# A change to a kernel

A Trainium2 kernel in raw Bass. Each change is traced through the code before it is run; then its result is given, and at the end why.

## The inputs

From the reference program:

~~~python
D_MODEL = 1024
BATCH = 1
SEQ = 256
DEPTH = 1
RET_HEADS = 8
RET_DK = 64
RET_DV = 128
DN_HEADS = 8
DN_DK = 128
DN_DV = 128
CHUNK = 128
SHORT_CONV = 4
FFN_CONV = 3
D_FF = 2816
ROPE_BASE = 10000.0
EPS = 1e-6
GN_EPS = 1e-5
RET_QK = RET_HEADS * RET_DK
RET_V = RET_HEADS * RET_DV
DN_QK = DN_HEADS * DN_DK
DN_V = DN_HEADS * DN_DV
SPLITS = (RET_QK, RET_QK, RET_V, RET_V, DN_QK, DN_QK, DN_V, DN_V, DN_HEADS, DN_HEADS, D_MODEL, D_MODEL)
D_IN = sum(SPLITS)
DN_CONV_CH = 2 * DN_QK + DN_V
DEPTH_2 = 2
N_META = 16
N_MIXERS = 2
EXPAND = 2
D_INNER = EXPAND * D_MODEL
RMS_EPS = 1e-6
N_RWKV_LAYERS = (DEPTH_2 + 1) // 2
N_MLA_LAYERS = DEPTH_2 // 2
RWKV_HEAD = 64
RWKV_HEADS = D_INNER // RWKV_HEAD
DECAY_LORA = 64
AAA_LORA = 64
RWKV_WIDTHS = (D_INNER, D_INNER, D_INNER, D_INNER, DECAY_LORA, AAA_LORA)
N_LERP = len(RWKV_WIDTHS)
RWKV_IN = sum(RWKV_WIDTHS)
GN_EPS_2 = 64e-5
MLA_HEADS = 16
QK_NOPE = 128
QK_ROPE = 64
V_HEAD = 128
Q_LORA = 512
KV_LORA = 256
Q_BLOCK = 128
def setup_inputs(seed=0):
    out = dict(first_inputs(seed))
    for name, value in second_inputs(seed + 1).items():
        if name != "x":
            out[name + "_2"] = value
    return out
def setup_inputs(seed=0):
    import zlib
    import numpy as np
    out = dict(_drawn_inputs(seed))
    spreads = {}
    factors = {'ffn_conv_b': 3.617,
     'rwkv_k_k_2': 3.21,
     'rwkv_ln_w_2': 2.977,
     'mla_q_norm_2': 5.043,
     'mla_kv_norm_2': 3.786,
     'rwkv_ln_b_2': 3.705}
    for name, (base, spread) in spreads.items():
        noise = np.random.default_rng([zlib.crc32(name.encode()), seed]).standard_normal(out[name].shape)
        drawn = base * np.exp(spread * noise) if base else spread * noise
        out[name] = __import__('jax').numpy.asarray(drawn.astype(out[name].dtype))
    for name, factor in factors.items():
        out[name] = (out[name] * factor).astype(out[name].dtype)
    return out
~~~

## The kernel

This version passes the check below. Parts that the changes do not touch are left out, as marked.

~~~python
from contextlib import ExitStack
import numpy as np
import concourse.bass as bass
from concourse import mybir
F32 = mybir.dt.float32
F32R = mybir.dt.float32r
ALU = mybir.AluOpType
ACT = mybir.ActivationFunctionType
AX_X = mybir.AxisListType.X
P = 128
D = 1024
DT = D // P
T1 = 256
META = 16
# ... lines 15 to 17 left out
DFF = 2816
FT = DFF // P
# ... lines 20 to 25 left out
AH = 16
LEVELS = 7
EPS = 1e-6
GN_EPS = 1e-5
GN_EPS_2 = 64e-5
DECAY_C = float(np.exp(-0.5))
SCALE_A = float(192 ** -0.5)
# ... lines 33 to 38 stand in the diff
UB = 8
HALVES = 3
SLOTS = 6
HALF_RING = (84, 123)
GATES_FIRST = 10
GATES_WHOLE = 4
SPLITS = (512, 512, 1024, 1024, 1024, 1024, 1024, 1024, 8, 8, 1024, 1024)
# ... lines 46 to 49 left out
def weight_order():
# ... lines 51 to 68 left out
    for m in range(FT):
        order += outs("w_up", 0, [m], DT) + outs("w_up", DFF, [m], DT)
    order += outs("w_down", 0, range(8), FT)
# ... lines 72 to 149 left out
VECTORS = [("g_mix", 8), ("ret_norm_g", 8), ("dn_conv_w", 96), ("dn_norm_g", 1), ("g_ffn", 8),
           ("ffn_conv_w", 132), ("ffn_conv_b", 44), ("g_final", 8), ("norm_pre_2", 16), ("norm_post_2", 16),
# ... lines 152 to 221 left out
def build(nc, xT, metaT, wstream, vecs, consts, decays, wdbda, wlora, outT):
    ctx = ExitStack()
    with ctx:
# ... lines 225 to 227 left out
        def S(name):
            if name not in sems:
                sems[name] = ctx.enter_context(nc.semaphore(name))
            return sems[name]
# ... lines 232 to 238 left out
        rs = sb("rs", [P, T2])
# ... lines 240 to 244 left out
        with ExitStack() as over_arena:
# ... lines 246 to 248 left out
            w_lo1 = part("w_lo1", [P, HALVES, UB * P])
            part("up_to_cols", [P, AT_COLS - AT_SCORES - HALVES * UB * P], F32)
            in_lo = part("in_lo", [P, DT, T1])
            w_hi1 = part("w_hi1", [P, HALVES, UB * P])
        with ExitStack() as over_arena:
            part("arena_start", [P, FFN_END], F32)
            w_hi2, w_lo2 = part("w_hi2", [P, HALVES, UB * P]), part("w_lo2", [P, HALVES, UB * P])
            u_hi, u_lo = part("u_hi", [P, DT, T1]), part("u_lo", [P, DT, T1])
            prod_hi, prod_lo = part("prod_hi", [P, FT, T1]), part("prod_lo", [P, FT, T1])
        with ExitStack() as over_arena:
            part("arena_start2", [P, MLA_END], F32)
            w_hi3, w_lo3 = part("w_hi3", [P, HALVES, UB * P]), part("w_lo3", [P, HALVES, UB * P])
# ... lines 261 to 263 left out
        with ExitStack() as over_arena:
# ... lines 265 to 267 left out
            w_hi_rw = part("w_hi_rw", [P, HALVES, UB * P])
            part("up_to_xg_lo", [P, XG_LO - W_HI_RW - HALVES * UB * P], F32)
# ... lines 270 to 273 left out
        def area(at, *dims, of=None):
            n = int(np.prod(dims))
            assert at + n <= ARENA, (at, n)
            v = (arena if of is None else of)[:, at:at + n]
            if len(dims) == 2:
                v = v.rearrange("p (a b) -> p a b", a=dims[0])
            elif len(dims) == 3:
                v = v.rearrange("p (a b c) -> p a b c", a=dims[0], b=dims[1])
            elif len(dims) == 4:
                v = v.rearrange("p (a b c d) -> p a b c d", a=dims[0], b=dims[1], c=dims[2])
            taken[0] = at + n
            return v
        raw = area(0, 24, T1 + 3)
        dz, gr, gd = area(0, 8, T1), area(2048, 8, T1), area(4096, 8, T1)
# ... lines 288 to 302 left out
        decay_parts = [area(AT_SCORES + HALVES * UB * P, 3, T1), area(AT_COLS + DT * T1 + HALVES * UB * P, 2, T1),
# ... lines 304 to 320 left out
        kbg = area(taken[0], 2, P)
        kdec = area(taken[0], 2, P)
        eg = area(taken[0], 2, P)
        qd = area(taken[0], 2, P)
        w1T = area(6216 + 6144 + 2048 * 4, 2, P)
        vn0 = area(taken[0], 2, P)
# ... lines 327 to 332 stand in the diff
        xs = area(0, 3, DT, T2)
        dx = [sq[:, t, :] for t in range(6)] + [area(7 * DT * T2 + t * T2, T2) for t in range(2)]
        xs_wa = [area(2 * DT * T2, DT, T2), area(5 * DT * T2, DT, T2)]
        gin = area(6 * DT * T2, 2, 5, T2)
        mids, fcol = area(taken[0], 2), area(taken[0], 3, 2)
        mu1 = area(taken[0], 6 * DT)
        assert taken[0] <= W_HI_RW
        yo = area(W_HI_RW + HALVES * UB * P, PAIRS, T2)
# ... lines 341 to 356 left out
        sqr, sdn = rs[:, :], sd[:, :]
# ... lines 358 to 402 left out
        def V(name, t, rows_=P):
            return vec[0:rows_, VOFF[name] + t:VOFF[name] + t + 1]
# ... lines 405 to 419 left out
        def over(ap, n):
            r, c = ap.shape
            return ap.unsqueeze(1).to_broadcast([r, n, c])
        def out_bank(t):
            return bank[1 - t if t < 2 else t]
        block = ctx.enter_context(nc.Block())
        outputs = gemm_sizes()
        starts = np.cumsum([0] + outputs)
        assert starts[-1] == NBLOCKS, (starts[-1], NBLOCKS)
        last_reader = [int(np.searchsorted(starts, min((c + 1) * CB, NBLOCKS), side="left")) for c in range(NCHUNKS)]
# ... lines 430 to 439 stand in the diff
        assert rw_block % CB == 0 and HALF_RING[0] * CB > rw_block and rw_end % 2 == 0
        head_block = NBLOCKS - 8 * IT - sum([4 * (hd % 2 == 0) + 4 + 2 + DT for hd in range(AH)])
        unit_start += list(range(head_block, NBLOCKS - 8 * IT, UB))
        assert head_block % CB == 0 and ffn_end % 2 == 0
        unit_at = {b: i for i, b in enumerate(unit_start)}
# ... lines 445 to 451 stand in the diff
        def unit_used(i):
            if end_of_unit[i] is not None:
                return S("proj_done"), end_of_unit[i]
            return S("unit_used"), sum(1 for n in range(i + 1) if end_of_unit[n] is None)
        end_of_unit = [ends_output(i) for i in range(len(unit_start))]
        def ring_at(b):
# ... lines 458 to 460 left out
        def unit(i):
            at = ring_at(unit_start[i])
            whole = ring[:, at:at + UB * P]
            if ffn_end <= i < rw_end:
                return whole, w_hi_rw[:, i % HALVES, :], ring_lo[:, at:at + UB * P], unit_start[i] // CB
            hi, lo = (w_hi1, w_lo1) if i < first_units else (w_hi2, w_lo2) if i < ffn_end else (w_hi3, w_lo3)
            return whole, hi[:, i % HALVES, :], lo[:, i % HALVES, :], unit_start[i] // CB
# ... lines 468 to 473 left out
        def _(sp):
# ... lines 475 to 478 left out
            for c in range(NCHUNKS):
# ... lines 480 to 482 left out
                if last is not None and last * CB in unit_at and not ffn_end <= unit_at[last * CB] < rw_end:
                    sp.wait_ge(S("w_lo_even"), unit_at[last * CB] // 2 + 1)
                    sp.wait_ge(S("w_lo_odd"), unit_at[last * CB] // 2 + 1)
                elif last is not None:
                    sp.wait_ge(S("proj_done"), last_reader[last])
                sp.dma_start(ring[:, SLOT[c] * CB * P:(SLOT[c] + 1) * CB * P], wstream[c])\
                  .then_inc(loaded[SLOT[c]], 16)
                if c in (16, 384 // CB + SLOTS):
# ... lines 491 to 494 left out
                    else:
                        sp.wait_ge(S("proj_done"), 44)
# ... lines 497 to 505 left out
        def _(pe):
# ... lines 507 to 509 left out
            def weights(width=1):
                b = blk[0]
                c = b // CB
                if c > seen[0]:
                    seen[0] = c
                    wait_loaded(pe, c)
                at = ring_at(b)
                blk[0] += width
                return ring[:, at:at + width * P]
            def free_bank():
                if pn[0] >= 2:
                    pe.wait_ge(S("proj_taken"), pn[0] - 1)
                b = bank[pn[0] % 2]
                pn[0] += 1
                return b
            def project(rhs, kt, T, signal=None, base=0):
                b = free_bank()
                for k in range(kt):
                    if signal is not None:
                        pe.wait_ge(S(signal), base + k + 1)
                    ins = nc.tensor.matmul(b[:, 0:T], weights(), rhs(k), start=k == 0, stop=k == kt - 1)
                ins.then_inc(S("proj_done"), 1)
            def project_split(x_hi, x_lo, kt, signal=None, base=0, T=T1):
                b = free_bank()
                for k in range(kt):
                    j = (blk[0] - unit_start[0]) % UB
                    i = unit_at[blk[0] - j]
                    if j == 0:
                        pe.wait_ge(S(("w_lo_even", "w_lo_odd")[i % 2]), i // 2 + 1)
                    blk[0] += 1
                    if signal is not None:
                        pe.wait_ge(S(signal), base + k + 1)
                    hi, lo = [x[:, j * P:(j + 1) * P] for x in unit(i)[1:3]]
                    nc.tensor.matmul(b[:, 0:T], hi, x_hi[:, k, :], start=k == 0, stop=False)
                    nc.tensor.matmul(b[:, 0:T], hi, x_lo[:, k, :], start=False, stop=False)
                    ins = nc.tensor.matmul(b[:, 0:T], lo, x_hi[:, k, :], start=False, stop=k == kt - 1)
                    if j == UB - 1 and k != kt - 1:
                        ins.then_inc(S("unit_used"), 1)
                ins.then_inc(S("proj_done"), 1)
            def project_tokens(lhs, kt, spans):
                b0 = blk[0]
                for t, (a, n) in enumerate(spans):
                    blk[0] = b0
                    b = free_bank()
                    for k in range(kt):
                        ins = nc.tensor.matmul(b[0:n, :], lhs(k)[:, a:a + n], weights(4), start=k == 0, stop=k == kt - 1)
                    ins.then_inc(S("proj_done"), 1)
            squares = [0]
            def sum_tile(t, nt, T, slot=0):
                squares[0] += 1
                pe.wait_ge(S("norm_sq"), squares[0])
                ins = nc.tensor.matmul(bank[2][:, 0:T], C("ones"), sq[:, slot + t, 0:T], start=t == 0, stop=t == nt - 1)
                if t == nt - 1:
                    ins.then_inc(S("norm_sum"), 1)
            def norm(nt, T, slot=0):
                for t in range(nt):
                    sum_tile(t, nt, T, slot)
            def project_and_sum(rhs, kt, T, signal=None):
                for m in range(DT + 2):
                    if m < DT:
                        project(rhs, kt, T, None if m else signal)
                    if m >= 2:
                        sum_tile(m - 2, DT, T)
# ... lines 573 to 575 left out
            for m in range(8):
                project_split(in_hi, in_lo, DT, None if m else "u_lo_ready")
# ... lines 578 to 584 left out
            for _m in range(24):
                project_split(in_hi, in_lo, DT)
# ... lines 587 to 592 left out
            for _m in range(8):
                project_split(in_hi, in_lo, DT)
# ... lines 595 to 605 left out
            def ret_fill(slot):
                while ret_filled[0] < ret_fill_end(slot):
                    k = ret_filled[0] % DT
                    if k == 0:
                        ret_current[0] = free_bank()
                    ins = nc.tensor.matmul(ret_current[0][:, 0:T1], weights(), uT(k), start=k == 0, stop=k == DT - 1)
                    if k == DT - 1:
                        ins.then_inc(S("proj_done"), 1)
# ... lines 614 to 652 left out
            def dn_fill(upto):
                while dn_filled[0] < upto:
                    j, k = divmod(dn_filled[0], DT)
                    if k == 0:
                        if j == 8:
                            pe.wait_ge(S("ret_gated"), 1)
                        dn_current[0] = free_bank()
                    x = u[:, k, 0:T1] if j < 8 else ro[:, k, :]
                    ins = nc.tensor.matmul(dn_current[0][:, 0:T1], weights(), x, start=k == 0, stop=k == DT - 1)
                    if k == DT - 1:
                        ins.then_inc(S("proj_done"), 1)
# ... lines 664 to 753 left out
            first_two = [free_bank(), free_bank()]
            for ks in (range(6), range(6, DT)):
                if ks[0] == 6:
                    pe.wait_ge(S("dn_gated"), 4)
                for m in range(2):
                    for k in ks:
                        ins = nc.tensor.matmul(first_two[m][:, 0:T1], weights(), conv[:, 16 + k, :], start=k == 0, stop=k == DT - 1)
                    if ks[0] == 6:
# ... lines 762 to 770 stand in the diff
            nc.tensor.matmul(bank[2][:, 0:T1], C("ones"), sq[:, 0, 0:T1], start=True, stop=False)
            nc.tensor.matmul(bank[3][:, 0:T2], C("ones"), sqw[:, 0, :], start=True, stop=False)
            squares[0] += 2 * DT
            pe.wait_ge(S("norm_sq"), squares[0])
            nc.tensor.matmul(bank[2][:, 0:T1], C("ones"), sq[:, DT - 1, 0:T1], start=False, stop=True)
            pe.wait_ge(S("norm_mix"), 2)
            nc.tensor.matmul(bank[3][:, 0:T2], C("ones"), sqw[:, DT - 1, :], start=False, stop=True).then_inc(S("norm_sum"), 1)
            first_two = [free_bank(), free_bank()]
            for k in range(DT):
                pe.wait_ge(S("lerped"), k + 1)
                for m in range(2):
                    ins = nc.tensor.matmul(first_two[m][:, 0:T2], weights(), xg[:, k, :], start=k == 0, stop=k == DT - 1)
                    if k == DT - 1:
                        ins.then_inc(S("proj_done"), 1)
            for g in range(2, PAIRS):
                if g == GATES_FIRST:
                    b = free_bank()
                    pe.wait_ge(S("lerped"), 3 * DT)
                    for k in range(DT):
                        w = weights()
# ... lines 791 to 793 left out
                    ins.then_inc(S("proj_done"), 1)
                if g < GATES_WHOLE:
                    project(lambda k: xg[:, k, :], DT, T2)
                else:
                    project_split(xg_hi, xg_lo, DT, "u_lo_ready" if g == GATES_WHOLE else None, 2 * DT, T=T2)
            filled = [0]
            current = [None]
            def fill(upto):
                while filled[0] < upto:
# ... lines 803 to 807 left out
                    if q == 0 and j in (R_K, R_R):
                        pe.wait_ge(S("u_lo_ready"), 3 * DT + DT * (j == R_R) + k + 1)
                    elif q == 0 and j == R_V:
                        pe.wait_ge(S("prod_split"), FT + k + 1)
                    if k == 0:
# ... lines 813 to 816 left out
                        current[0] = free_bank()
# ... lines 818 to 831 left out
                    if k == RW_OUTS[j] - 1:
                        ins.then_inc(S("proj_done"), 1)
# ... lines 834 to 836 left out
            def fill_out(n):
                for t, k, ends in out_blocks[outs_filled[0]:outs_filled[0] + n]:
# ... lines 839 to 842 left out
                    ins = nc.tensor.matmul(out_bank(t)[:, 0:T2], weights(), yo[:, k, :], start=k == 0, stop=k == IT - 1)
                    if ends:
                        ins.then_inc(S("proj_done"), 1)
# ... lines 846 to 1006 left out
            for i in range(4):
                sum_tile(i, DT, T2)
            fill_out(IT)
            for i in range(4, 6):
                sum_tile(i, DT, T2)
            fill_out(IT)
            for i in range(6, 8):
                sum_tile(i, DT, T2)
# ... lines 1015 to 1018 left out
            for m in range(2 + 1):
                project(u2, DT, T2, None if m else "u_tile", 2 * DT)
            norm(2, T2)
            for _m in range(4):
                project(u2, DT, T2)
# ... lines 1024 to 1030 left out
            def project_q(hd):
                if hd % 2 == 0:
                    project_split(cqn_hi, cqn_lo, 4, T=T2)
                    raw = pn[0]
                project_split(cqn_hi, cqn_lo, 4, T=T2)
# ... lines 1036 to 1039 left out
            def project_k(hd):
                project_split(ckvn_hi, ckvn_lo, 2, T=T2)
# ... lines 1042 to 1078 left out
            project_split(u2_hi, u2_lo, DT, T=T2)
            pe.wait_ge(S("kr_ready"), 1)
            for hd in range(AH):
# ... lines 1082 to 1088 left out
                if hd + 1 < AH:
                    project_k(hd + 1)
                    project_split(u2_hi, u2_lo, DT, T=T2)
# ... lines 1092 to 1094 left out
            project_and_sum(lambda k: om[:, k, :], IT, T2)
            assert blk[0] == NBLOCKS
        @block.scalar
        def _(act):
# ... lines 1099 to 1101 left out
            def link(ins):
                chain[0] += 1
                ins.then_inc(S("act_chain"), 1)
                act.wait_ge(S("act_chain"), chain[0])
            def take(out, func=ACT.Copy, rows_=slice(0, P), n=T1, **kw):
                i = taken_n[0]
                taken_n[0] += 1
                act.wait_ge(S("proj_done"), i + 1 + parts_done[0])
                nc.scalar.activation(out, bank[i % 2][rows_, 0:n], func, **kw).then_inc(S("proj_taken"), 1)
# ... lines 1111 to 1113 left out
            def norm_root(T, width):
                norm_n[0] += 1
                act.wait_ge(S("norm_sum"), norm_n[0])
                nc.scalar.activation(sd[:, 0:T], bank[2][:, 0:T], ACT.Sqrt, bias=eps_col(0), scale=1.0 / width)\
# ... lines 1118 to 1125 left out
            def split_hi(upto):
                while split[0] < min(upto, len(unit_start)):
                    i = split[0]
                    split[0] += 1
                    whole, hi, _, c = unit(i)
                    wait_loaded(act, c)
                    if i >= HALVES:
                        act.wait_ge(*unit_used(i - HALVES))
                    nc.scalar.activation(hi, whole, ACT.Copy).then_inc(S("w_hi_ready"), 1)
            def root_table():
                nc.scalar.activation(eps_col(3), eps_col(0), ACT.Sqrt)
            def take_for_sum(outs, base):
                root_table()
                for b in range(DT + 1):
                    if b < DT:
                        if base:
                            split_hi(down_units(b))
                        take(outs[:, b, :])
# ... lines 1144 to 1149 stand in the diff
                taken_n[0] += 1
                if b is None:
                    b = bank[i % 2]
                act.wait_ge(S("proj_done"), i + 1 + parts_done[0])
                norm_square(b[:, 0:T2], slot, T2)
                nc.scalar.activation(out, b[:, 0:T2], ACT.Copy, **kw).then_inc(S("proj_taken"), 1)
# ... lines 1156 to 1159 left out
            split_hi(1)
            for t in range(DT):
                act.wait_ge(S("u_tile"), t + 1)
                nc.scalar.activation(in_hi[:, t, :], u[:, t, 0:T1], ACT.Copy).then_inc(S("u_hi_ready"), 1)
            split_hi(HALVES)
            act.wait_ge(S("vec_loaded"), 16)
            act.wait_ge(S("con_loaded"), 16)
            for b in range(8):
                split_hi(b + HALVES)
                take(qkraw[:, b, :])
            for g in range(2):
                for t in range(2):
                    take(vtok[:, t, g * 512:(g + 1) * 512], n=512)
                if g == 0:
                    split_hi(8 + HALVES)
            def take_conv(b):
                i = taken_n[0]
                taken_n[0] += 1
                act.wait_ge(S("proj_done"), i + 1)
                nc.scalar.activation(raw[:, b, 3:], bank[i % 2][:, 0:T1], ACT.Copy)
                w = V("dn_conv_w", 72 + CONV_FROM[b // 8] + b % 8)
                nc.scalar.activation(conv[:, b, :], bank[i % 2][:, 0:T1], ACT.Copy, scale=w).then_inc(S("proj_taken"), 1)
# ... lines 1182 to 1186 left out
            for b in range(24):
                split_hi(8 + b + HALVES)
                take_conv(b)
            for b in range(8):
                split_hi(min(32 + b + HALVES, first_units))
                take(rgate[:, b, :])
                if b == 0:
                    act.wait_ge(S("dbda_done"), 1)
                    nc.scalar.activation(rows[0:8, 0, :], bank[2][0:8, 0:T1], ACT.Sigmoid)
                    nc.scalar.activation(rows[0:8, 1, :], bank[2][0:8, T1:2 * T1], ACT.Identity, bias=V("dt_bias", 0, 8))\
                        .then_inc(S("row_y"), 1)
                elif b == 3:
# ... lines 1199 to 1201 left out
                    nc.scalar.activation(sd[0:8, 0:1], V("a_log", 0, 8), ACT.Exp).then_inc(S("row_ln"), 1)
# ... lines 1203 to 1205 left out
            def ret_take(slot):
                while (ret_took[0] + 1) * DT <= ret_fill_end(slot):
                    b = ret_took[0]
                    take((dz, gr)[b // 8][:, b % 8, :])
# ... lines 1210 to 1252 left out
            def dn_take(upto):
                while (dn_took[0] + 1) * DT <= upto:
                    b = dn_took[0]
                    take((gd, u)[b // 8][:, b % 8, 0:T1])
# ... lines 1257 to 1260 left out
            def dn_tokens(g):
                act.wait_ge(S("dn_grams"), g + 1)
                for i in range(2):
                    hd = 2 * g + i
                    for c in range(2):
                        m = 2 * i + c
                        nc.scalar.activation(vb[:, m, :], bank[6][:, m * P:(m + 1) * P], ACT.Copy, scale=cols[:, 8 * c + hd:8 * c + hd + 1])
                    nc.scalar.activation(kdec[:, i, :], bank[7][:, 2 * i * P:(2 * i + 1) * P], ACT.Copy, scale=cols[:, 32 + hd:33 + hd])
                    ins = nc.scalar.activation(kbg[:, i, :], bank[7][:, (2 * i + 1) * P:(2 * i + 2) * P], ACT.Copy,
                                               scale=cols[:, 40 + hd:41 + hd])
# ... lines 1271 to 1309 left out
                nc.scalar.activation(vn1, bank[4][:, 0:256], ACT.Copy).then_inc(S("dn_v1_taken"), 1)
                dn_take(dn_fill_end(g, "v1"))
                act.wait_ge(S("dn_o"), g + 1)
                nc.scalar.activation(sq2, bank[5][:, :], ACT.Square).then_inc(S("dn_o_sq"), 1)
            dn_root(3)
            nc.scalar.activation(gr, gr, ACT.Sigmoid)
# ... lines 1316 to 1327 stand in the diff
            def take_up(m, j):
                i = taken_n[0]
                taken_n[0] += 1
                s = 2 * (m % 2) + j
                act.wait_ge(S("proj_done"), i + 1)
                nc.scalar.activation(up[:, s, 2:], bank[i % 2][:, 0:T1], ACT.Copy)
                nc.scalar.activation(upc[:, s, :], bank[i % 2][:, 0:T1], ACT.Identity, scale=V("ffn_conv_w", 2 * 44 + j * FT + m),
                                     bias=V("ffn_conv_b", j * FT + m)).then_inc(S("proj_taken"), 1)
# ... lines 1336 to 1353 stand in the diff
            for b in range(DT):
                split_hi(down_units(b))
                take(down[:, b, :])
                if b == 0:
                    nc.scalar.activation(sqw[:, :, 0:META], h[:, :, 0:META], ACT.Square)
                act.wait_ge(S("h_tile"), DT + b + 1)
                norm_square(h[:, b, META:], b, T1)
                nc.scalar.activation(sqw[:, b, META:], h[:, b, META:], ACT.Square, scale=V("g_final", b)).then_inc(S("norm_sq"), 1)
# ... lines 1362 to 1364 left out
            nc.scalar.activation(sd[:, META:], bank[3][:, META:T2], ACT.Sqrt, bias=eps_col(4), scale=1.0 / D)
            nc.scalar.activation(sd[:, 0:META], bank[3][:, 0:META], ACT.Sqrt, bias=eps_col(0), scale=1.0 / D).then_inc(S("norm_sd"), 1)
            nc.scalar.activation(sd1, bank[2][:, 0:T1], ACT.Sqrt, bias=eps_col(0), scale=1.0 / D).then_inc(S("norm_sd"), 1)
            def scale(dst, row, t):
                nc.scalar.activation(dst[:, t, :], u[:, t, :], ACT.Copy, scale=mu1[:, 8 * row + t:8 * row + t + 1])\
# ... lines 1370 to 1373 left out
            split_hi(ffn_end + 1)
            for t in range(DT + 1):
                if t < DT:
                    act.wait_ge(S("rw_u"), t + 1)
                    scale(xg, 3, t)
                if t >= 1:
                    act.wait_ge(S("lerped"), t)
                    nc.scalar.activation(xg_hi[:, t - 1, :], xg[:, t - 1, :], ACT.Copy).then_inc(S("u_hi_ready"), 1)
            split_hi(ffn_end + HALVES)
            rounded = [0]
            def round_x(n):
                for _i in range(n):
# ... lines 1386 to 1388 left out
                    nc.scalar.activation(x_hi[:, x, t, :], xs[:, x, t, :], ACT.Copy).then_inc(S("u_hi_ready"), 1)
            for g in range(PAIRS):
                if g == GATES_FIRST:
                    act.wait_ge(S("proj_done"), taken_n[0] + 1)
# ... lines 1393 to 1397 left out
                take(yo[:, g, :], ACT.Silu, n=T2)
                split_hi(ffn_end + max(HALVES, g))
# ... lines 1400 to 1402 left out
            def square_key(q):
                act.wait_ge(S("proj_taken"), taken_n[0] - (q > 0))
                nc.scalar.activation(kk2, gin[:, q % 2, 2, :], ACT.Square, scale=V("rwkv_k_k_2", q)).then_inc(S("rw_kk2"), 1)
            def take_rwkv(q, j):
# ... lines 1407 to 1411 left out
                if j == R_K:
                    if q >= 2:
                        act.wait_ge(S("rw_feats"), q - 1)
                    take(gin[:, q % 2, 2, :], n=T2)
                    if q == 0:
                        square_key(q)
                elif j in (R_W, R_A):
                    i = j - R_W
                    take(gin[:, q % 2, i, :], ACT.Tanh, n=T2, bias=half_bias[:, i * PAIRS + q:i * PAIRS + q + 1], scale=0.5)
                    if j == R_W and q > 0:
                        square_key(q)
                elif j == R_KK:
                    if q >= 1:
                        act.wait_ge(S("rw_feats"), q)
                    take(sdk, ACT.Sqrt, n=T2)
                elif j in (R_R, R_V):
                    take(gin[:, q % 2, 3 if j == R_R else 4, :], n=T2)
                else:
                    if q >= 3:
                        act.wait_ge(S("rw_pair_done"), q - 2)
                    take(bonv[:, q % 3, :], n=T2)
# ... lines 1433 to 1437 left out
            def exponentials(q):
                act.wait_ge(S("rw_cs"), q + 1)
                link(nc.scalar.activation(Wc, cs, ACT.Exp, scale=-DECAY_C))
                nc.scalar.activation(Wi, cs, ACT.Exp, scale=DECAY_C)
                nc.scalar.activation(fcol[:, q % 3], fcol[:, q % 3], ACT.Exp, scale=-DECAY_C)
                nc.scalar.activation(Wp, dd, ACT.Exp, scale=-DECAY_C).then_inc(S("rw_w"), 1)
# ... lines 1444 to 1481 left out
            def split_rw(q, j):
                split_hi(min(rw_pairs + 3 * q + {R_K: 0, R_R: 1, R_V: 2}[j] + 1, rw_end))
# ... lines 1484 to 1492 left out
            for p in range(PAIRS):
# ... lines 1494 to 1517 left out
                for i, c in enumerate((1, 2, 0)):
# ... lines 1519 to 1524 left out
                    nc.scalar.activation(tok[0:n, p % 2, c, 2, :], b[0:n, 256:384], ACT.Copy, scale=-1.0)\
# ... lines 1526 to 1559 left out
            for b, t in enumerate(OUT_ENDS + [5, 6, 7]):
                take_and_square(mo[:, t, :], b, out_bank(t), scale=V("norm_post_2", t))
# ... lines 1562 to 1594 left out
            def take_k_gate(hd):
# ... lines 1596 to 1602 left out
                act.wait_ge(S("proj_done"), i + 1 + parts_done[0])
# ... lines 1604 to 1606 left out
                nc.scalar.activation(atanh, bank[i % 2][:, 0:T2], ACT.Tanh, scale=0.5).then_inc(S("proj_taken"), 1)
# ... lines 1608 to 1633 left out
        def _(dve):
            chain = [0]
            V_ = nc.vector
            def link(ins):
                chain[0] += 1
                ins.then_inc(S("dve_chain"), 1)
                dve.wait_ge(S("dve_chain"), chain[0])
            norm_n = [0]
            def norm(outs, srcs, gains, T, signal, **kw):
                norm_n[0] += 1
                dve.wait_ge(S("norm_sd"), norm_n[0])
                link(V_.reciprocal(rs[:, 0:T], sd[:, 0:T]))
                for o, s, g in zip(outs, srcs, gains):
                    ins = V_.scalar_tensor_tensor(out=o, in0=s, scalar=g, in1=rs[:, 0:T], op0=ALU.mult, op1=ALU.mult)
# ... lines 1648 to 1653 left out
            norm([u[:, t, 0:T1] for t in range(DT)], [h[:, t, META:] for t in range(DT)],
                 [V("g_mix", t) for t in range(DT)], T1, "u_tile")
            evens = [0]
            def split_even(upto):
                while 2 * evens[0] < min(upto, len(unit_start)):
                    split_lo(dve, V_, 2 * evens[0], "w_lo_even")
                    evens[0] += 1
            both = [first_units]
            def split_both(upto):
                while both[0] < upto:
                    split_lo(dve, V_, both[0], ("w_lo_even", "w_lo_odd")[both[0] % 2])
                    both[0] += 1
            split_even(1)
            for t in range(DT):
                dve.wait_ge(S("u_tile"), t + 1)
                dve.wait_ge(S("u_hi_ready"), t + 1)
                V_.tensor_tensor(in_lo[:, t, :], u[:, t, 0:T1], in_hi[:, t, :].bitcast(F32), ALU.subtract).then_inc(S("u_lo_ready"), 1)
# ... lines 1671 to 1674 left out
            link(V_.tensor_tensor(qk, qkraw, over(cosb, 8), ALU.mult))
            for g in range(4):
                ins = V_.tensor_tensor(qkraw[:, 2 * g:2 * g + 2, :], bank[3 + g][:, :].rearrange("p (a b) -> p a b", a=2),
                                       over(sinb, 2), ALU.mult)
            link(ins)
            V_.tensor_tensor(qk, qk, qkraw, ALU.add).then_inc(S("qk_ready"), 1)
# ... lines 1681 to 1685 left out
            def rows_decay():
                dve.wait_ge(S("row_ln"), 1)
                dve.wait_ge(S("row_abs"), 1)
                link(V_.tensor_tensor(rows[0:8, 1, :], rows[0:8, 1, :], rows[0:8, 5, :], ALU.add))
                link(V_.tensor_scalar(rows[0:8, 1, :], rows[0:8, 1, :], sd[0:8, 0:1], -1.0, ALU.mult, ALU.mult))
                link(V_.memset(rows[0:8, 5, :], 1.0))
                for c in range(2):
                    t = slice(c * CH, (c + 1) * CH)
                    ins = V_.tensor_tensor_scan(rows[0:8, 2, t], rows[0:8, 5, t], rows[0:8, 1, t], 0.0, ALU.mult, ALU.add)
# ... lines 1695 to 1697 left out
            for s, first in enumerate(CONV_FROM):
# ... lines 1699 to 1701 left out
                for n, tap in enumerate((0, 1, 2)):
                    split_even(min(ahead + 2 * n + 2, first_units))
                    for b in range(8):
                        w = V("dn_conv_w", tap * 24 + first + b)
                        src, dst = raw[:, 8 * s + b, tap:tap + T1], conv[:, 8 * s + b, :]
                        ins = V_.scalar_tensor_tensor(out=dst, in0=src, scalar=w, in1=dst, op0=ALU.mult, op1=ALU.add)
# ... lines 1708 to 1712 left out
            split_even(first_units)
# ... lines 1714 to 1725 left out
            for g in range(4):
# ... lines 1727 to 1729 left out
                for i in range(2):
                    hd = 2 * g + i
                    ins = V_.scalar_tensor_tensor(out=ro[:, hd, :], in0=bank[7 - 3 * (g % 2)][:, i * T1:(i + 1) * T1],
                                                  scalar=V("ret_norm_g", hd), in1=rn[:, i * T1:(i + 1) * T1], op0=ALU.mult, op1=ALU.mult)
# ... lines 1734 to 1747 left out
            idd = over(C("ident"), 4)
# ... lines 1749 to 1753 left out
            def dn_scale(g, i):
                dve.wait_ge(S("dn_inv"), 4 * g + 4)
                V_.scalar_tensor_tensor(out=conv[:, 16 + 2 * g + i, :], in0=bank[5][:, i * T1:(i + 1) * T1], scalar=V("dn_norm_g", 0),
# ... lines 1757 to 1763 left out
            for g in range(4):
# ... lines 1765 to 1774 left out
                link(V_.tensor_tensor(Ea, Em, over(C("strict"), 4), ALU.mult))
# ... lines 1776 to 1779 left out
                link(V_.tensor_tensor(Ea, ATd, over(C("pair"), 4), ALU.mult))
                V_.tensor_tensor(first_halves(Upd[1]), by_bit1(Ea), by_bit1(over(C("ident"), 4)), ALU.add).then_inc(S("dn_step"), 1)
                for l in range(1, LEVELS):
                    dve.wait_ge(S("dn_y"), 6 * g + l)
                    V_.tensor_tensor(Wd, bank[2][:, 0:2 * P].rearrange("p (a b) -> p a b", a=2), over(pmask[:, l - 1, :], 2), ALU.mult)\
# ... lines 1785 to 1808 left out
                    elif l == 4:
                        link(V_.tensor_tensor(Em, Em, over(C("causal"), 4), ALU.mult))
# ... lines 1811 to 1816 left out
            V_.tensor_tensor(gr, gr, u[:, :, 0:T1], ALU.mult)
            dve.wait_ge(S("proj_taken"), 68 + 8)
            for b in range(8):
                dve.wait_ge(S("proj_done"), 68 + 8 + b + 1)
                V_.tensor_tensor(gd[:, b, :], gd[:, b, :], bank[b % 2][:, 0:T1], ALU.mult).then_inc(S("proj_taken"), 1)
                dve.wait_ge(S("proj_taken"), 68 + 8 + b + 1)
                V_.tensor_tensor(gr[:, b, :], gr[:, b, :], gd[:, b, :], ALU.add).then_inc(S("merged"), 1)
            def add_to_h(outs, first, base):
                for b in range(DT):
                    if base:
                        split_both(down_units(b))
                    dve.wait_ge(S("proj_taken"), first + b + 1)
                    V_.tensor_tensor(h[:, b, META:], h[:, b, META:], outs[:, b, :], ALU.add).then_inc(S("h_tile"), 1)
                    if base and 1 <= b < DT - 1:
                        dve.wait_ge(S("norm_sq"), 2 * DT + 2 * b + 2)
                        link(V_.tensor_tensor(sq[:, 0, 0:T1], sq[:, 0, 0:T1], sq[:, b, 0:T1], ALU.add))
                        link(V_.tensor_tensor(sqw[:, 0, :], sqw[:, 0, :], sqw[:, b, :], ALU.add))
# ... lines 1834 to 1840 left out
                    dve.wait_ge(S("norm_sq"), 4 * DT)
                    add_eps(DT - 1)
                else:
                    dve.wait_ge(S("h_tile"), DT)
            def add_eps(t):
                ins = V_.scalar_tensor_tensor(out=sqw[:, t, META:], in0=sq[:, t, 0:T1], scalar=float(EPS), in1=sqw[:, t, META:],
# ... lines 1847 to 1854 stand in the diff
                dve.wait_ge(S("u_tile"), DT + t + 1)
                dve.wait_ge(S("u_hi_ready"), DT + t + 1)
                V_.tensor_tensor(u_lo[:, t, :], u[:, t, 0:T1], u_hi[:, t, :].bitcast(F32), ALU.subtract).then_inc(S("u_lo_ready"), 1)
            V_.memset(up[:, :, 0:2], 0.0).then_inc(S("up_zeroed"), 1)
            def lower_prod(m):
# ... lines 1860 to 1866 stand in the diff
                    s = 2 * ((m - 1) % 2)
                    V_.tensor_tensor(prod[:, m - 1, :], prod[:, m - 1, :], upc[:, s + 1, :], ALU.mult).then_inc(S("ffn_prod"), 1)
# ... lines 1869 to 1877 stand in the diff
                            src, dst = up[:, s + j, tap:tap + T1], upc[:, s + j, :]
                            ins = V_.scalar_tensor_tensor(out=dst, in0=src, scalar=w, in1=dst, op0=ALU.mult, op1=ALU.add)
                        if tap == 0:
                            link(ins)
                    ins.then_inc(S("upc_ready"), 1)
            lower_prod(FT - 1)
            n0 = 92 + 2 * FT
# ... lines 1885 to 1887 left out
            V_.tensor_scalar(mu1, vec[:, VOFF["rwkv_mu_2"]:VOFF["rwkv_mu_2"] + 6 * DT], -1.0, 1.0, ALU.mult, ALU.add)
# ... lines 1889 to 1892 left out
            link(V_.reciprocal(rs[:, :], sd[:, :]))
            V_.tensor_tensor(u[:, :, 0:META], u[:, :, 0:META], over(rs[:, 0:META], DT), ALU.mult)
            for t in range(DT + 1):
                if t < DT:
                    V_.scalar_tensor_tensor(out=u[:, t, META:], in0=h[:, t, META:], scalar=gain2[:, t:t + 1], in1=rs[:, META:],
                                            op0=ALU.mult, op1=ALU.mult).then_inc(S("rw_u"), 1)
                if t >= 1:
                    dve.wait_ge(S("rw_scaled"), t)
                    V_.scalar_tensor_tensor(out=xg[:, t - 1, 1:], in0=u[:, t - 1, 0:T2 - 1], scalar=V("rwkv_mu_2", 3 * DT + t - 1),
                                            in1=xg[:, t - 1, 1:], op0=ALU.mult, op1=ALU.add).then_inc(S("lerped"), 1)
            def mix(dst, row, t):
                V_.scalar_tensor_tensor(out=dst[:, t, :], in0=dx[t], scalar=V("rwkv_mu_2", row * DT + t),
                                        in1=u[:, t, :], op0=ALU.mult, op1=ALU.add).then_inc(S("lerped"), 1)
            def lower_x(out, whole, hi, n):
                dve.wait_ge(S("u_hi_ready"), 2 * DT + n)
                V_.tensor_tensor(out, whole, hi.bitcast(F32), ALU.subtract).then_inc(S("u_lo_ready"), 1)
            def lower_gate_weights(i):
                split_both(ffn_end + i + 1)
# ... lines 1911 to 1914 left out
            def final_norm(t):
                dve.wait_ge(S("norm_mix"), 3)
                V_.scalar_tensor_tensor(out=h[:, t, META:], in0=h[:, t, META:], scalar=V("g_final", t), in1=sd1,
# ... lines 1918 to 1944 left out
            dve.wait_ge(S("proj_done"), n0 + DT + GATES_FIRST + 1)
# ... lines 1946 to 1954 left out
            def scale_norm(p):
                dve.wait_ge(S("rw_sd"), p + 1)
                link(V_.reciprocal(sdn, sdn))
                V_.scalar_tensor_tensor(out=sdn, in0=bank[5][:, 0:T2], scalar=V("rwkv_ln_w_2", p), in1=sdn, op0=ALU.mult, op1=ALU.mult)\
                    .then_inc(S("rw_normed"), 1)
            def finish(p):
                dve.wait_ge(S("rw_normed"), p + 1)
                link(V_.scalar_tensor_tensor(out=sdn, in0=sdn, scalar=V("rwkv_ln_b_2", p), in1=bonv[:, p % 3, :], op0=ALU.add, op1=ALU.add))
                V_.tensor_tensor(yo[:, p, :], sdn, yo[:, p, :], ALU.mult).then_inc(S("rw_pair_done"), 1)
            def chain_state(p, c):
                dve.wait_ge(S("rw_state"), 2 * p + c + 1)
                if c == 1:
                    link(V_.tensor_tensor(S0, S0, bank[5][:, 0:P], ALU.add))
# ... lines 1968 to 1971 left out
            def lower_rw(q, j):
                split_both(min(rw_pairs + 3 * q + {R_K: 0, R_R: 1, R_V: 2}[j] + 1, rw_end))
            def feats_sums(q):
                sg = gin[:, q % 2, 0, :]
                dve.wait_ge(S("proj_taken"), p0 + rw_at(q, R_A) + 1)
                link(V_.tensor_scalar(gin[:, q % 2, 0:2, :], gin[:, q % 2, 0:2, :], 0.5, 0.5, ALU.mult, ALU.add))
                link(V_.tensor_tensor_scan(cs, C("reset", T2), sg, 0.0, ALU.mult, ALU.add))
# ... lines 1979 to 1982 left out
            def feats_decay(q):
                sg = gin[:, q % 2, 0, :]
                V_.tensor_tensor(fcol[:, q % 3], cs[:, META - 1:META + CH:CH], mids, ALU.add)
                V_.tensor_tensor(dd, cs, sg, ALU.subtract).then_inc(S("rw_cs"), 1)
            def feats_gain(q):
                link(V_.tensor_scalar(kp, gin[:, q % 2, 1, :], 1.0, V("rwkv_k_a_2", q), ALU.subtract, ALU.mult))
            def feats_key(q):
                dve.wait_ge(S("proj_taken"), p0 + rw_at(q, R_K) + 1)
                link(V_.scalar_tensor_tensor(out=kp, in0=kp, scalar=1.0, in1=gin[:, q % 2, 2, :], op0=ALU.add, op1=ALU.mult))
# ... lines 1992 to 1996 left out
            def feats_bonus(q):
                dve.wait_ge(S("proj_taken"), p0 + rw_at(q, R_R) + 1)
                V_.scalar_tensor_tensor(out=tk, in0=gin[:, q % 2, 3, :], scalar=V("rwkv_r_k_2", q), in1=kp, op0=ALU.mult, op1=ALU.mult)
# ... lines 2000 to 2005 left out
            def feats_unit(q):
                a, k = gin[:, q % 2, 1, :], gin[:, q % 2, 2, :]
                link(V_.scalar_tensor_tensor(out=kkn, in0=k, scalar=V("rwkv_k_k_2", q), in1=kkn, op0=ALU.mult, op1=ALU.mult))
# ... lines 2009 to 2022 left out
            for p in range(PAIRS):
# ... lines 2024 to 2027 left out
                for i, c in enumerate((1, 2, 0)):
# ... lines 2029 to 2039 left out
                    if c == 2:
                        dve.wait_ge(S("rw_grams_taken"), 3 * p + 2)
                        V_.tensor_tensor(first_halves(Up[1]), by_bit1(GG[:, p % 2, :, 0:P]), by_bit1(over(C("ident"), 4)), ALU.add)
                dve.wait_ge(S("rw_grams_taken"), 3 * p + 3)
                V_.tensor_tensor(first_halves(U0p[1][0:META]), by_bit1(G0[0:META, p % 2, :, 0:META]),
                                 by_bit1(over(C("ident", META, META), 2)), ALU.add)\
# ... lines 2046 to 2051 left out
                for l in range(1, LEVELS):
# ... lines 2053 to 2055 left out
                    V_.tensor_tensor(Wr, bank[2][:, 0:2 * P].rearrange("p (a b) -> p a b", a=2), over(pmask[:, l - 1, :], 2), ALU.mult)\
# ... lines 2057 to 2109 left out
            def post(layer):
# ... lines 2111 to 2115 left out
                for t in range(0, DT, 2):
                    two = slice(t, t + 2)
                    link(V_.tensor_tensor(mixed[:, two, :], mixed[:, two, :], over(rs[:, :], 2), ALU.mult))
                    V_.tensor_tensor(h[:, two, :], h[:, two, :], mixed[:, two, :], ALU.add).then_inc(S("h_tile"), 2)
# ... lines 2120 to 2131 left out
            V_.tensor_tensor(kr[:, 1, :], kr[:, 1, :], kr[:, 0, :], ALU.add).then_inc(S("kr_ready"), 1)
# ... lines 2133 to 2144 left out
            def rotate_q(hd):
# ... lines 2146 to 2149 left out
                V_.tensor_tensor(q[:, 2, :], q[:, 1, :], q[:, 0, :], ALU.add).then_inc(S("qr_ready"), 1)
            def gated(hd):
                g = hin[:, hd % 2, 2, :]
                dve.wait_ge(S("proj_taken"), gate_taken[hd])
                V_.scalar_tensor_tensor(out=g, in0=atanh, scalar=1.0, in1=g, op0=ALU.add, op1=ALU.mult).then_inc(S("at_gated"), 1)
# ... lines 2155 to 2163 left out
            for hd in range(AH):
# ... lines 2165 to 2170 left out
                V_.tensor_tensor(pr2[0:META, pb, :], bank[4][0:META, 0:T2], C("amask2", T2, META), ALU.add).then_inc(S("at_masked"), 1)
# ... lines 2172 to 2191 left out
        def _(pool):
# ... lines 2193 to 2201 left out
            pool.wait_ge(S("proj_done"), 92 + 2 * FT + DT)
# ... lines 2203 to 2206 left out
            for t in range(DT):
                pool.wait_ge(S("u_hi_ready"), 5 * DT + t + 1)
                nc.gpsimd.tensor_tensor(x_lo[:, 2, t, :], xs[:, 2, t, :], x_hi[:, 2, t, :].bitcast(F32), ALU.subtract)\
                    .then_inc(S("prod_split"), 1)
                pool.wait_ge(S("prod_split"), FT + t + 1)
# ... lines 2212 to 2262 left out
~~~

## The check

Each version is built for the chip and then run in the instruction-level simulator with its race detector on. The run must end, and the outputs must be finite and agree with the reference within bounds. A version can fail by a data race, a semaphore race, a deadlock, NaN or inf, wrong values, a read of memory that it has not written, or a refusal by the build. The simulator fills memory that was never written with NaN and refuses most reads of bytes that still belong to an earlier tile.

## Change 1, to the kernel above

~~~diff
--- before.py
+++ after.py
@@ -33,6 +33,7 @@
 ARENA = 31872
 AT_QK, AT_SCORES, AT_COLS = 14408, 20552, 26104
 MLA_END = 16240
+UP_EARLY = 4
 FFN_END = 2064 + (FT + DT) * T1
 W_HI_RW, XG_LO = 15888, 25904
 CB = 16
@@ -327,6 +328,7 @@
         S1 = area(taken[0], 2, P)
         up = area(0, 4, T1 + 2)
         upc = area(1040, 4, T1)
+        hg = area(20000, DT, T1)
         prod = area(2064, FT, T1)
         down = area(taken[0], 8, T1)
         assert taken[0] == FFN_END
@@ -430,10 +432,11 @@
         unit_start = list(range(0, 64, UB)) + list(range(128, 384, UB))
         first_units = len(unit_start)
         ffn_block = int(starts[92])
-        ffn_units = (2 * FT * DT + DT * FT) // UB
-        unit_start += [ffn_block + i * UB for i in range(ffn_units)]
+        ffn_units = ((2 * FT - UP_EARLY) * DT + DT * FT) // UB
+        unit_start += [ffn_block + (UP_EARLY + i) * UB for i in range(ffn_units)]
+        up_units = first_units + 2 * FT - UP_EARLY
         ffn_end = len(unit_start)
-        rw_block = ffn_block + ffn_units * UB
+        rw_block = ffn_block + (UP_EARLY + ffn_units) * UB
         unit_start += [rw_block + i * UB for i in range(GATES_WHOLE, GATES_FIRST)]
         unit_start += [rw_block + (i + 1) * UB for i in range(GATES_FIRST, PAIRS + 3 * PAIRS)]
         rw_pairs, rw_end = ffn_end + PAIRS - GATES_WHOLE, len(unit_start)
@@ -445,7 +448,7 @@
         def head_units(block):
             return min(rw_end + (block - head_block) // UB + HALVES, len(unit_start))
         def down_units(b):
-            return min(first_units + 2 * FT + 3 + FT * (b + 1) // UB, ffn_end)
+            return min(up_units + 3 + FT * (b + 1) // UB, ffn_end)
         def ends_output(i):
             end = unit_start[i] + UB
             return int(np.searchsorted(starts, end)) if end in starts else None
@@ -762,9 +765,22 @@
                         ins.then_inc(S("proj_done"), 1)
             for _m in range(6):
                 project(lambda k: conv[:, 16 + k, :], DT, T1)
-            project_and_sum(lambda k: gr[:, k, :], DT, T1, "merged")
-            for m in range(2 * FT):
-                project_split(u_hi, u_lo, DT, None if m else "u_lo_ready", DT)
+            for m in range(DT):
+                project(lambda k: gr[:, k, :], DT, T1, None if m else "merged")
+                if m >= 2:
+                    sum_tile(m - 2, DT, T1)
+            b = free_bank()
+            for k in range(DT):
+                if k == DT - 2:
+                    sum_tile(DT - 2, DT, T1)
+                    sum_tile(DT - 1, DT, T1)
+                pe.wait_ge(S("hg_ready"), k + 1)
+                ins = nc.tensor.matmul(b[:, 0:T1], weights(), hg[:, k, :], start=k == 0, stop=k == DT - 1)
+            ins.then_inc(S("proj_done"), 1)
+            for m in range(1, UP_EARLY):
+                project(lambda k: hg[:, k, :], DT, T1)
+            for m in range(UP_EARLY, 2 * FT):
+                project_split(u_hi, u_lo, DT, "u_lo_ready" if m == UP_EARLY else None, DT)
             for m in range(DT):
                 project_split(prod_hi, prod_lo, FT, None if m else "prod_split")
             pe.wait_ge(S("norm_mix"), 1)
@@ -1144,6 +1160,9 @@
                     if b >= 1:
                         act.wait_ge(S("h_tile"), base + b)
                         norm_square(h[:, b - 1, META:], b - 1, T1)
+                        nc.scalar.activation(hg[:, b - 1, :], h[:, b - 1, META:], ACT.Copy, scale=V("g_ffn", b - 1))\
+                            .then_inc(S("hg_ready"), 1)
+                split_hi(first_units + 2)
                 norm_root(T1, D)
             def take_and_square(out, slot, b=None, **kw):
                 i = taken_n[0]
@@ -1316,12 +1335,14 @@
             nc.scalar.activation(gd, gd, ACT.Sigmoid).then_inc(S("gates_ready"), 1)
             taken_n[0] += 8
             act.wait_ge(S("merged"), 8)
-            split_hi(first_units + HALVES)
             take_for_sum(conv, 0)
-            for t in range(DT):
-                act.wait_ge(S("u_tile"), DT + t + 1)
-                nc.scalar.activation(u_hi[:, t, :], u[:, t, 0:T1], ACT.Copy).then_inc(S("u_hi_ready"), 1)
             act.wait_ge(S("up_zeroed"), 1)
+            for b in range(UP_EARLY):
+                take(up[:, b, 2:])
+                if b < 2:
+                    for t in range(4 * b, 4 * b + 4):
+                        act.wait_ge(S("u_tile"), DT + t + 1)
+                        nc.scalar.activation(u_hi[:, t, :], u[:, t, 0:T1], ACT.Copy).then_inc(S("u_hi_ready"), 1)
             def up_silu(m):
                 act.wait_ge(S("upc_ready"), m + 1)
                 nc.scalar.activation(prod[:, m, :], upc[:, 2 * (m % 2), :], ACT.Silu).then_inc(S("up_silu"), 1)
@@ -1336,18 +1357,22 @@
             def round_prod(m):
                 act.wait_ge(S("ffn_prod"), m + 1)
                 nc.scalar.activation(prod_hi[:, m, :], prod[:, m, :], ACT.Copy).then_inc(S("prod_hi_ready"), 1)
-            for m in range(FT):
-                split_hi(first_units + 2 * m + 3)
-                if m >= 1:
+            up_silu(0)
+            for m in range(2, FT):
+                n = first_units + 2 * m - UP_EARLY
+                split_hi(n + 3)
+                if m > 2:
                     up_silu(m - 1)
-                if m >= 2:
-                    act.wait_ge(S("ffn_prod"), m - 1)
+                act.wait_ge(S("ffn_prod"), m - 1)
                 take_up(m, 0)
-                split_hi(first_units + 2 * m + 4)
+                if m == 2:
+                    up_silu(1)
+                split_hi(n + 4)
                 take_up(m, 1)
-                if m >= 1:
-                    round_prod(m - 1)
-            split_hi(first_units + 2 * FT + 3)
+                if m == 2:
+                    round_prod(0)
+                round_prod(m - 1)
+            split_hi(up_units + 3)
             up_silu(FT - 1)
             round_prod(FT - 1)
             root_table()
@@ -1847,8 +1872,8 @@
                                               op0=ALU.mult, op1=ALU.add)
                 if t:
                     ins.then_inc(S("norm_mix"), 1)
-            split_both(first_units + HALVES)
             add_to_h(conv, 68 + 16, 0)
+            split_both(first_units + 2)
             norm([u[:, t, 0:T1] for t in range(DT)], [h[:, t, META:] for t in range(DT)],
                  [V("g_ffn", t) for t in range(DT)], T1, "u_tile")
             for t in range(DT):
@@ -1860,7 +1885,8 @@
                 dve.wait_ge(S("prod_hi_ready"), m + 1)
                 V_.tensor_tensor(prod_lo[:, m, :], prod[:, m, :], prod_hi[:, m, :].bitcast(F32), ALU.subtract).then_inc(S("prod_split"), 1)
             for m in range(FT + 1):
-                split_both(first_units + 2 * m + 3)
+                n = first_units + 2 * m - UP_EARLY
+                split_both(n + 3)
                 if m >= 1:
                     dve.wait_ge(S("up_silu"), m)
                     dve.wait_ge(S("upc_ready"), m)
@@ -1869,9 +1895,15 @@
                 if m >= 2:
                     lower_prod(m - 2)
                 if m < FT:
-                    split_both(first_units + 2 * m + 4)
+                    split_both(n + 4)
                     dve.wait_ge(S("proj_taken"), 92 + 2 * m + 2)
                     s = 2 * (m % 2)
+                    if 2 * m < UP_EARLY:
+                        link(V_.tensor_tensor(up[:, s:s + 2, 2:], up[:, s:s + 2, 2:], over(rs[:, 0:T1], 2), ALU.mult))
+                        for j in range(2):
+                            ins = V_.tensor_scalar(upc[:, s + j, :], up[:, s + j, 2:], V("ffn_conv_w", 2 * 44 + j * FT + m),
+                                                   V("ffn_conv_b", j * FT + m), ALU.mult, ALU.add)
+                        link(ins)
                     for tap in range(2):
                         for j in range(2):
                             w = V("ffn_conv_w", tap * 44 + j * FT + m)
~~~

### Trace

1. The hunks in order:
   - Constants: `UP_EARLY = 4`.
   - Areas: `hg = area(20000, DT, T1)` takes arena columns 20000 to 22048.
   - Units: `ffn_units`, `unit_start` and `up_units` drop the first four up outputs from the split units.
   - `down_units` is rebased on `up_units`.
   - PE: `project_and_sum` is opened up, outputs 92 to 95 read `hg` unsplit behind `hg_ready`, and split outputs start at m = 4.
   - ACT `take_for_sum`: writes `hg`, increments `hg_ready`, then calls `split_hi(first_units + 2)`.
   - ACT after it: the early `split_hi` goes; `act.wait_ge(S("up_zeroed"), 1)` now stands before the four takes into `up`, and the `u_hi` writes sit inside that loop.
   - ACT up loop: starts at m = 2, with `up_silu(0)` ahead of it.
   - DVE: `split_both` is moved after `add_to_h` and shortened; the unit counts in the up loop are shifted.
   - DVE: for m = 0 and 1, `up` is scaled by `rs` and `upc` is formed by `tensor_scalar`.

2. Units. `first_units` = 64/8 + 256/8 = 8 + 32 = 40. `ffn_units` = ((44 - 4)*8 + 8*22)/8 = 496/8 = 62, so `ffn_end` = 102, which is even, as the assert asks. `rw_block` = `ffn_block` + 66*8 = `ffn_block` + 528, as before (352 + 176). `up_units` = 40 + 40 = 80. At m = 4 on PE, `blk[0]` has advanced 32 blocks past `ffn_block`, so `unit_at` finds unit 40. At m = 43 it finds unit 79, and the down outputs begin at unit 80. The numbering agrees.

3. Does `hg` fall on live data? `down` ends at 9744. `w_hi2` is 9744 to 12816, `w_lo2` to 15888, `u_hi` to 17936, `u_lo` to 19984 and `prod_hi` to 25616. `hg` therefore overlaps only `prod_hi` among the FFN buffers. The first `prod_hi` write is `round_prod(0)` at m = 2, after `take_up(2, 0)` and `take_up(2, 1)`, whose `proj_done` waits require outputs 96 and 97. PE read `hg` for outputs 92 to 95 earlier, and matmuls complete in program order. That reuse is covered.

4. Earlier owners of 20000 to 22048 include `w_lo1` (20552 to 23624) and the delta scratch `w1T` and `vn0`. Their printed readers on PE precede the output projections whose `proj_done` ACT has passed before the first `hg` write. ACT also waits for `h_tile`, which DVE increments after its delta work. The buffer ending at 20552 is defined in omitted lines, so its last reader cannot be checked from them.

5. Is each `hg` tile written before it is read? ACT at b = 1 waits `h_tile` 1, writes `hg[:, 0, :]` and increments `hg_ready` to 1. At b = 8 it writes tile 7 and reaches 8. PE waits `hg_ready` k + 1. At k = 6 it also takes sums 6 and 7, whose `norm_sq` increments come from the same ACT passes. Those passes depend on `take` of outputs already issued by PE and on DVE's `h_tile`, not on output 92. No cycle is formed here.

6. Could ACT's `split_hi(first_units + 2)` block? Units 40 and 41 lie in the chunk two after `ffn_block`. Six slots earlier are blocks of output projections, already finished. The `unit_used` index is 37 or 38, from the first group, finished long before. DVE's `split_both(first_units + 2)` needs those halves, and ACT produces them before `norm_root`. `norm_root` needs `norm_sum`, which PE gives inside output 92. All of these can proceed, so DVE reaches its norm and raises `u_tile` to 16.

7. The moved wait needs its producer. ACT now runs `act.wait_ge(S("up_zeroed"), 1)` directly after `take_for_sum(conv, 0)`. The only printed increment is DVE's `V_.memset(up[:, :, 0:2], 0.0).then_inc(S("up_zeroed"), 1)`. The diff leaves it in place, outside and after the `u_lo` loop. What does that loop wait for?

8. Each trip contains `dve.wait_ge(S("u_hi_ready"), DT + t + 1)`. At t = 0 this asks for 9. ACT's `in_hi` loop at the start supplied increments 1 to 8. Increments 9 to 16 come from the `u_hi[:, t, :]` copies. The later `lower_x` wait `2 * DT + n` confirms that exactly 16 belong to these two loops, so no hidden increment fills the 9th.

9. In the old order ACT wrote the eight `u_hi` tiles first and only then waited for `up_zeroed`. In the new order those copies stand inside `for b in range(UP_EARLY)`, behind the wait. ACT waits for `up_zeroed` = 1 with `u_hi_ready` at 8. DVE waits for `u_hi_ready` = 9 with its memset still ahead. Each engine's stream is in order, and neither can pass its wait. PE finishes outputs 92 and 93, then stalls in `free_bank` for output 94, because ACT has not taken bank 0 again. Nothing outside this pair can raise either semaphore.

10. The places after the stall, briefly. DVE's scaling of `up` by `rs` uses SBUF operands and the `rs` from the preceding norm. RMS scaling commutes with the projection, and `hg` already carries `g_ffn`. Its taps read columns 0 and 1 as zeros and the rest scaled. For m = 0 it waits `proj_taken` 94, and for m = 1 it waits 96; ACT's takes 92 to 95 would supply these. `up_silu(0)` and `up_silu(1)` have `upc_ready` producers. No second fault appears in the printed lines.

11. Weighing: no earlier race or bad read was found in the printed lines. The two-engine cycle of step 9 holds on every schedule and is met right after the FFN norm. The forecast is a deadlock between ACT on `up_zeroed` and DVE on `u_hi_ready`.

Verdict before the run: it deadlocks (chance of passing: 3 in 100).

### Result

The version deadlocked.

~~~text
DeadlockException: Deadlock detected!
simulate(): machine quiescent with 8 timeline(s) still parked — deadlock:
  Core 0: ACT waits for DVE, DVE waits for ACT.
  Core 0: ACT is stuck at I-10934 (EventSemaphore, just before kernel.py:1126): up_zeroed (Sem236) is 0 and must be >= 1. DVE I-14476 (Memset, kernel.py:1883) would add 1, but comes 15 instructions after I-14454, where DVE is stuck.
  Core 0: DVE is stuck at I-14454 (TensorTensor, kernel.py:1882): u_hi_ready (Sem221) is 8 and must be >= 9. ACT I-10937 (Activation, kernel.py:1345) would add 1, but comes 2 instructions after I-10934, where ACT is stuck; 39 more instructions would add to it.
  Core 0: PL is stuck at I-17469 (Memset, kernel.py:2235): proj_done (Sem113) is 94 and must be >= 144. PE I-2646 (Matmult, kernel.py:533) would add 1, but comes 8 instructions after I-2638, where PE is stuck; 275 more instructions would add to it.
  Core 0: SP is stuck at I-186 (DMACopy, kernel.py:491): proj_done (Sem113) is 94 and must be >= 96. PE I-2646 (Matmult, kernel.py:533) would add 1, but comes 8 instructions after I-2638, where PE is stuck; 275 more instructions would add to it.
  Core 0: PE is stuck at I-2638 (EventSemaphore, just before kernel.py:533): proj_taken (Sem121) is 92 and must be >= 93. ACT I-10935 (Activation, kernel.py:1126) would add 1, but comes 1 instruction after I-10934, where ACT is stuck; 271 more instructions would add to it.
~~~

## Trying a fix

Steps 7 to 9 found this fault. ACT at `up_zeroed` 0 of 1 precedes its `u_hi` copies; DVE at `u_hi_ready` 8 of 9 precedes the memset. The early takes stay where they are: moving the memset between DVE's norm and its `u_lo` loop breaks the cycle and keeps both waits.

~~~diff
--- before.py
+++ after.py
@@ -1877,9 +1877,9 @@
             norm([u[:, t, 0:T1] for t in range(DT)], [h[:, t, META:] for t in range(DT)],
                  [V("g_ffn", t) for t in range(DT)], T1, "u_tile")
+            V_.memset(up[:, :, 0:2], 0.0).then_inc(S("up_zeroed"), 1)
             for t in range(DT):
                 dve.wait_ge(S("u_tile"), DT + t + 1)
                 dve.wait_ge(S("u_hi_ready"), DT + t + 1)
                 V_.tensor_tensor(u_lo[:, t, :], u[:, t, 0:T1], u_hi[:, t, :].bitcast(F32), ALU.subtract).then_inc(S("u_lo_ready"), 1)
-            V_.memset(up[:, :, 0:2], 0.0).then_inc(S("up_zeroed"), 1)
             def lower_prod(m):
                 dve.wait_ge(S("prod_hi_ready"), m + 1)
~~~

The norm needs only `norm_sd`, which ACT has already given, so the memset runs and ACT passes to the takes and the `u_hi` copies. DVE's `proj_taken` wait of 94 still orders its tap reads after the memset, through ACT's wait. The count of `up_zeroed` and the areas do not change. The remaining risks are a race with an omitted earlier owner of the arena, and the accuracy of four unsplit outputs. Units 42 and 43 and the loops from m = 2 recount without a cycle. Chance of passing: 85 in 100.

The patched version passed the check.

The run confirms that the memset ahead of the `u_lo` loop ends the deadlock and that no later fault was hidden in the simulator; the patched version was not run on a chip. The patch cures the fault, adds no wait and gives up nothing of the change. Moving ACT's wait behind the `u_hi` copies would also break the cycle; takes 92 and 93 would then no longer order the memset before DVE's tap reads, but the `link` calls on later DVE instructions ahead of the taps would, as they cover earlier DVE writes elsewhere in this kernel.

## Why change 1 failed

The deciding rule comes from the code: each engine's stream stops at its wait, so two engines deadlock when each one's producer lies behind the other's wait. Before the change ACT made all eight `u_hi` copies first and waited for the memset afterwards. A chip would hang too, since the Trainium skill's page on debugging hangs lists unsatisfiable semaphore waits as a cause; not run there.

The trace in hindsight. The forecast was right, and for the real cause. Steps 7 to 9 decided it, and step 9's predictions match the message, down to where PE stopped. Step 4 rested partly on left-out lines about the buffer ending at 20552. The failing run does not settle step 10, but the patched version carries the same `hg`, unit-count and `rs` code and met the check, so the simulator found no second fault there. The trace named none.

To carry over. When a wait is moved ahead of work on one engine, find the increment that satisfies it and list every wait its engine meets first; if one of them needs the work now placed behind the moved wait, the two engines deadlock.
